# A change to a kernel

A Trainium2 kernel in Tile. Each change is traced through the code before it is run; then its result is given, and at the end why.

## The inputs

From the reference program:

~~~python
D_MODEL = 1024
BATCH = 1
SEQ = 1024
DEPTH = 2
DEC_BATCH = 1
DEC_SEQ = 32
PAST_LEN = 256
CHUNK = 64
N_MIXERS = 2
N_RET_LAYERS = (DEPTH + 1) // 2
N_GLA_LAYERS = DEPTH // 2
RET_HEADS = 4
RET_DK = D_MODEL // RET_HEADS
RET_DV = 2 * D_MODEL // RET_HEADS
RET_QK = RET_HEADS * RET_DK
RET_V = RET_HEADS * RET_DV
ROPE_BASE = 10000.0
GLA_HEADS = 4
GLA_DK = D_MODEL // 2 // GLA_HEADS
GLA_DV = D_MODEL // GLA_HEADS
GLA_QK = GLA_HEADS * GLA_DK
GLA_V = GLA_HEADS * GLA_DV
GLA_GATE_RANK = 16
GLA_TAU = 16.0
D_FF = 2816
CONV_W = 3
EPS = 1e-6
kernel_name = "hybrid_retention_gla_convffn_step"
_drawn_inputs = setup_inputs
def setup_inputs(seed: int = 0) -> dict:
    key = jax.random.key(seed)
    ks = jax.random.split(key, 24)
    nrm = lambda k, shape, s: jax.random.normal(k, shape, dtype=jnp.float32) * s
    D = D_MODEL
    return {
        "x_prompt": nrm(ks[0], (BATCH, SEQ, D), 1.0),
        "x_sample": nrm(ks[1], (DEC_BATCH, DEC_SEQ, D), 1.0),
        "state_ret": nrm(ks[2], (N_RET_LAYERS, DEC_BATCH, RET_HEADS, RET_DK, RET_DV), 0.5),
        "state_gla": nrm(ks[3], (N_GLA_LAYERS, DEC_BATCH, GLA_HEADS, GLA_DK, GLA_DV), 0.5),
        "cache_conv": nrm(ks[4], (DEPTH, DEC_BATCH, CONV_W - 1, 2 * D_FF), 1.0),
        "norm_mix": 1.0 + nrm(ks[5], (DEPTH, D), 0.02),
        "norm_ffn": 1.0 + nrm(ks[6], (DEPTH, D), 0.02),
        "norm_final": 1.0 + nrm(ks[7], (D,), 0.02),
        "ret_w_in": nrm(ks[8], (N_RET_LAYERS, D, 2 * RET_QK + 2 * RET_V), D ** -0.5),
        "ret_gn_g": 1.0 + nrm(ks[9], (N_RET_LAYERS, RET_HEADS, RET_DV), 0.02),
        "ret_w_out": nrm(ks[10], (N_RET_LAYERS, RET_V, D), RET_V ** -0.5),
        "gla_w_in": nrm(ks[11], (N_GLA_LAYERS, D, 2 * GLA_QK + 2 * GLA_V + GLA_GATE_RANK), D ** -0.5),
        "gla_w_a2": nrm(ks[12], (N_GLA_LAYERS, GLA_GATE_RANK, GLA_QK), GLA_GATE_RANK ** -0.5),
        "gla_b_a": nrm(ks[13], (N_GLA_LAYERS, GLA_QK), 0.01),
        "gla_norm_g": 1.0 + nrm(ks[14], (N_GLA_LAYERS, GLA_HEADS, GLA_DV), 0.02),
        "gla_w_out": nrm(ks[15], (N_GLA_LAYERS, GLA_V, D), GLA_V ** -0.5),
        "ffn_w_up": nrm(ks[16], (DEPTH, D, 2 * D_FF), D ** -0.5),
        "ffn_conv_w": nrm(ks[17], (DEPTH, CONV_W, 2 * D_FF), CONV_W ** -0.5),
        "ffn_conv_b": nrm(ks[18], (DEPTH, 2 * D_FF), 0.01),
        "ffn_w_down": nrm(ks[19], (DEPTH, D_FF, D), D_FF ** -0.5),
    }
def setup_inputs(seed=0):
    import zlib
    import numpy as np
    out = dict(_drawn_inputs(seed))
    spreads = {}
    factors = {'norm_final': 2.859,
     'ret_gn_g': 3.52,
     'gla_b_a': 8.0,
     'gla_norm_g': 6.459,
     'ffn_conv_b': 5.482}
    for name, (base, spread) in spreads.items():
        noise = np.random.default_rng([zlib.crc32(name.encode()), seed]).standard_normal(out[name].shape)
        drawn = base * np.exp(spread * noise) if base else spread * noise
        out[name] = __import__('jax').numpy.asarray(drawn.astype(out[name].dtype))
    for name, factor in factors.items():
        out[name] = (out[name] * factor).astype(out[name].dtype)
    return out
~~~

## The kernel

This version passes the check below. Parts that the changes do not touch are left out, as marked.

~~~python
from contextlib import ExitStack
import numpy as np
import concourse.bass as bass
import concourse.tile as tile
from concourse import mybir
from concourse._compat import with_exitstack
F32 = mybir.dt.float32
F32R = mybir.dt.float32r
U32 = mybir.dt.uint32
AF = mybir.ActivationFunctionType
ALU = mybir.AluOpType
PSUM = bass.MemoryType.PSUM
P = 128
D = 1024
KT = 8
TP = 1024
TS = 32
# ... lines 18 to 20 left out
TH = 264
CQ = [(c * TH, TH) for c in range(4)]
CM = [(0, 384), (384, 384), (768, 288)]
RH, RDK, RDV = 4, 256, 512
GH, GDK, GDV = 4, 128, 256
NF = 22
# ... lines 27 to 42 left out
def trunk_kernel(ctx: ExitStack, tc: tile.TileContext, io):
    nc = tc.nc
    V, S, G, PE = nc.vector, nc.scalar, nc.gpsimd, nc.tensor
    def pool(name, bufs=1, **kw):
        return tc.tile_pool(name=name, bufs=bufs, reuse_waits="tile", **kw)
    cp = ctx.enter_context(pool("cp"))
    wp = ctx.enter_context(pool("wp"))
# ... lines 50 to 55 left out
    def order(ins, after):
        tc.add_manual_dep(ins.ins, after.ins.name,
                          mybir.DependencyInfo(mybir.DependencyClass.NoSync,
                                               mybir.DependencyReason.DATA),
                          reason="activation tables")
# ... lines 61 to 74 left out
        return wp.tile([P, D], F32, tag="raw", name=name, bufs=3)
    def w_tile(name):
        return wp.tile([P, D], F32R, tag="w", name=name, bufs=10)
    def load_w(src, dst=None, after=None, queue=nc.sync, raw=None):
        i = uid()
        behind = None
        if raw is None:
            raw = raw_tile(f"raw{i}")
        else:
            raw, behind = raw
        load = queue.dma_start(raw, src)
        if behind is not None:
            order(load, behind)
        hi, lo = dst or (w_tile(f"whi{i}"), w_tile(f"wlo{i}"))
        ins = S.copy(hi, raw), V.tensor_tensor(lo, raw, hi.bitcast(F32), op=ALU.subtract)
        if after is not None:
            for a, b in zip(ins, after):
                if b is not None:
# ... lines 93 to 99 stand in the diff
    def weights(*key, after=None):
        return ahead.pop(key) if key in ahead else load_w(io[key[0]][key[1:]], None, after)
    def proj(ps, w, c0, n):
        hi, lo = w
        for kt in range(KT):
            k = slice(kt * P, kt * P + P)
            rh = xh[:, kt, c0:c0 + n]
            PE.matmul(ps, hi[:, k], rh, start=kt == 0, stop=False)
            PE.matmul(ps, hi[:, k], xl[:, kt, c0:c0 + n], start=False, stop=False)
            mm = PE.matmul(ps, lo[:, k], rh, start=False, stop=kt == KT - 1)
        return mm
    sqb = [2]
    def sumsq(ss, kt, src, n, on_dve=False):
        def square(dst):
            if on_dve:
                V.tensor_tensor(dst, src, src, op=ALU.mult)
            else:
                S.activation(dst, src, AF.Square)
# ... lines 118 to 122 left out
        else:
# ... lines 124 to 126 left out
            eng.tensor_tensor(s_[:, :n], s_[:, :n], sq[:, :n], op=ALU.add)
    def split_x(idx, src, kt, c0, n):
        g = gcol[:, idx, kt:kt + 1]
        ins = S.activation(xh[:, kt, c0:c0 + n], src, AF.Copy, scale=g)
        V.scalar_tensor_tensor(xl[:, kt, c0:c0 + n], src, g, xh[:, kt, c0:c0 + n].bitcast(F32),
# ... lines 132 to 134 left out
    def rsqrt(r_, t_, m_):
# ... lines 136 to 142 left out
        V.tensor_tensor(t_, r_, r_, op=ALU.mult)
        V.scalar_tensor_tensor(t_, t_, -0.5, m_, op0=ALU.mult, op1=ALU.mult)
        return V.scalar_tensor_tensor(r_, t_, 1.5, r_, op0=ALU.add, op1=ALU.mult)
    def rms_a(ss, c, ps, again=False, after=None):
# ... lines 147 to 151 left out
        for m in range(3):
            for s_ in ss:
                mm = PE.matmul(ps[:, m:m + 1], s_[:, m * P:m * P + P], ones[:, 0:1],
                               start=s_ is ss[0], stop=s_ is ss[-1])
                if after is not None:
                    order(mm, after)
# ... lines 158 to 160 left out
        V.tensor_scalar(m_, ps[:, 0:3], 1.0 / D, EPS, op0=ALU.mult, op1=ALU.add)
# ... lines 162 to 166 left out
    def rms_b(dg, c, ps, copy=True):
        c0, n = CM[c]
        mm = PE.matmul(ps[:, :n], ones, dg.rearrange("p m t -> p (m t)")[:, :n], start=True, stop=True)
        if copy:
            S.copy(R[:, c0:c0 + n], ps[:, :n])
        return mm
# ... lines 173 to 180 left out
    joined, row_end = [], []
    def rms_row(ss, c0, n, ps, after=None, join=False):
        i = uid()
        if join:
            joined[:] = [G.tensor_tensor(ss[0][:, :n], ss[0][:, :n], ss[1][:, :n], op=ALU.add)]
            ss = ss[:1]
        ps = ps[:, :n]
        for j, s_ in enumerate(ss):
            mm = PE.matmul(ps, ones, s_[:, :n], start=j == 0, stop=j == len(ss) - 1)
            if not join:
                joined[:] = [mm]
            if after is not None:
                order(mm, after)
# ... lines 194 to 196 left out
        if table[0] is None:
            ins = V.tensor_scalar(m_, ps, 1.0 / D, EPS, op0=ALU.mult, op1=ALU.add)
            rsqrt(r_, t_, m_)
            return ins
        order(S.activation(t_, ps, AF.Ln, scale=1.0 / D, bias=epsc), table[0])
# ... lines 202 to 205 left out
        ins = V.tensor_scalar(m_, ps, 1.0 / D, EPS, op0=ALU.mult, op1=ALU.add)
        V.scalar_tensor_tensor(t_, t_, -0.5, m_, op0=ALU.mult, op1=ALU.mult)
        row_end[:] = [V.scalar_tensor_tensor(r_, t_, 1.5, r_, op0=ALU.add, op1=ALU.mult), squared]
        return ins
    def new_ss(depth=1):
        return [nps[0].tile([P, 384], F32, tag="ss", name=f"ss{uid()}", bufs=2 * depth) for _ in range(2)]
    def sample_x(pl):
        xs = pl.tile([P, KT, P], F32R, tag="xs", name=f"xs{uid()}")
        for j in range(4):
            S.copy(xs[:, :, j * TS:j * TS + TS], (xh if j < 3 else xl)[:, :, TP:T].bitcast(F32))
        return xs
    def value_rows(ps, w, t0, xs, x):
        for kt in range(KT):
            hi, lo = w(kt)
            if t0 < TP:
                ah = x(0, kt, t0)
                PE.matmul(ps, ah, hi, start=kt == 0, stop=False)
                PE.matmul(ps, ah, lo, start=False, stop=False)
                PE.matmul(ps, x(1, kt, t0), hi, start=False, stop=kt == KT - 1)
                continue
            if kt:
                PE.matmul(ps[:3 * TS], xs[:, kt, 0:3 * TS], lo, start=False, stop=False)
            PE.matmul(ps, xs[:, kt], hi, start=kt == 0, stop=kt == KT - 1)
            if kt == 0:
                PE.matmul(ps[:3 * TS], xs[:, kt, 0:3 * TS], lo, start=False, stop=False)
    def stack_left(dst, src, scale):
        a, b, c, d = [dst[j:j + TS] for j in range(0, P, TS)]
        S.activation(a, src, AF.Copy, scale=scale)
        V.scalar_tensor_tensor(b, src, scale, a.bitcast(F32), op0=ALU.mult, op1=ALU.subtract)
        S.activation(c, src, AF.Copy, scale=scale)
        S.activation(d, src, AF.Copy, scale=scale)
    def stack_v(dst, ps, r_):
        l = slice(2 * TS, 3 * TS)
        if r_ is None:
            return S.copy(dst, ps), V.tensor_tensor(dst[l], ps[l], dst[l].bitcast(F32), op=ALU.subtract)
# ... lines 241 to 264 stand in the diff
    def seven(X, wsrc, sm, snap_room, begin, put, first):
        W, unit = {}, {}
        def weight_sums(f, behind=None, mixed=None):
            for _ in weight_steps(f, behind, mixed, False):
                pass
        def weight_steps(f, behind, mixed, late):
            def x_steps(n, behind=None):
                for _ in range(n if mixed else 0):
                    ins = mixed.pop(0)()
                    x_end[0] = ins
                    if behind is not None:
                        order(ins, behind)
            def hold(ins, j):
                if behind is not None:
                    order(ins, behind[j])
            rg, rv = raw_tile(f"rg{uid()}"), raw_tile(f"rv{uid()}")
            for r, s_ in zip((rg, rv), wsrc(f)):
                nc.sync.dma_start(r, s_)
            a, b = slice(0, 512), slice(512, 1024)
            names = ("wgh", "wgl", "wv", "wsh", "wsl", "wth", "wtl")
            if first and f == 0:
                names = ("wgh", "wgl", "wth", "wtl", "wv", "wsh", "wsl")
            tiles = {}
            def tile(name):
                for n in names[len(tiles):names.index(name) + 1]:
                    tiles[n] = w_tile(f"{n}{uid()}")
                return tiles[name]
# ... lines 292 to 331 stand in the diff
            return t
        def product(f, s, i, after):
            m = first.get((f, s), ORD)[i]
            if i == 0:
                unit[f, s] = {}
                begin(f, s)
            d = unit[f, s]
            bank = {1: "a", 6: "a", 7: "a", 2: "b", 4: "b", 5: "c", 3: "c"}[m]
            if m == 4 and first and f == s == 0:
                bank = "d"
            if bank not in d:
                d[bank] = sm("pu")
            ps = d[bank][:, :TH]
            wh, wl = W[f][m]
            x = X[s][m]
            for kt in range(4):
                k = slice(kt * P, kt * P + P)
                mm = PE.matmul(ps, wh[:, k], x[:, 0, kt], start=m in (1, 2, 4, 5) and kt == 0, stop=False,
                               skip_group_check=True)
                if after is not None and kt == 0:
                    order(mm, after)
                PE.matmul(ps, wh[:, k], x[:, 1, kt], start=False, stop=False, skip_group_check=True)
                mm = PE.matmul(ps, wl[:, k], x[:, 0, kt], start=False, stop=kt == 3, skip_group_check=True)
            if m == 1:
                d[1] = snap(ps)
            elif m == 2:
                put(f, 0, s, 0, ALU.add, d[1], ps)
            elif m == 6:
                d[2] = snap(ps)
            elif m == 7:
                d[3] = snap(ps)
                put(f, 1, s, 1, ALU.add, d[3], d["c"])
                if 4 in d:
                    put(f, 1, s, 0, ALU.subtract, d[3], d[4])
            elif m == 4:
                d[4] = ps
                if 3 in d:
# ... lines 369 to 374 stand in the diff
    scr_og = io["scr_og"]
    scr_x = io["scr_x"]
    ident = cp.tile([P, P], F32, tag="ident", name="ident")
    def ones_ident():
        nc.sync.dma_start(ident, io["ident"])
    gk = []
    def gla_constants(gp):
        ba = gp.tile([P, GH], F32, tag="ba", name="ba")
        smask = gp.tile([P, 384], F32, tag="smask", name="smask")
        dmask = gp.tile([P, P], F32, tag="dmask", name="dmask")
        lmask = gp.tile([P, 4, P // 2], U32, tag="lmask", name="lmask")
# ... lines 386 to 394 left out
        S.copy(wa[:, :, 0:16], war)
# ... lines 396 to 398 left out
        S.copy(w2s[0:32], w2r)
        S.copy(w2s[32:64], w2r)
        V.tensor_tensor(w2s[64:96], w2r, w2s[0:32].bitcast(F32), op=ALU.subtract)
    def retention():
        es = ExitStack()
        qkp = es.enter_context(pool("qkp"))
        XP = XA.rearrange("p (c f j k t) -> p c f j k t", c=4, f=2, j=2, k=4)
# ... lines 406 to 428 left out
        for kind in ("s1", "pj", "v1", "o0", "o1", "v0", "s0"):
# ... lines 430 to 432 left out
        def split_state(st):
# ... lines 434 to 436 left out
            S.copy(sh, st)
# ... lines 438 to 440 left out
        def value_weights(h, after=(None, None)):
            dst = [None] * 3 + [[rb.tile([P, D], F32R, tag="wx", name=f"wx{uid()}", bufs=2) for _ in range(2)]]
# ... lines 443 to 446 left out
        for h in range(RH):
            wv, qk = wvs.pop(h), qks.pop(h)
# ... lines 449 to 451 left out
            def before(m):
# ... lines 453 to 482 left out
                else:
                    pl = ra.tile([P, P], F32R, tag="pl", name=f"pl{i}", bufs=2)
                    S.copy(ph, pm)
# ... lines 486 to 507 left out
                while norms and not samp:
                    norms.pop(0)(rsm)
                vh = ra.tile([P, RDV], F32R, tag="vh", name=f"vh{i}", bufs=2)
                if samp:
                    split = stack_v(vh, psv, None)
                else:
                    vl = ra.tile([P, RDV], F32R, tag="vl", name=f"vl{i}", bufs=2)
                    split = (S.copy(vh, psv),
                             V.tensor_tensor(vl, psv, vh.bitcast(F32), op=ALU.subtract))
                if m == 4:
                    if h + 1 < RH:
                        wvs[h + 1] = value_weights(h + 1, split)
                    else:
                        d1s[0].early(0, split)
                if m == 2 and h == 0:
                    for j in range(4):
                        for f in range(2):
                            S.copy(xs[:, 4 * f:4 * f + 4, j * TS:j * TS + TS].rearrange("p k (c t) -> p k c t", c=4),
# ... lines 526 to 528 left out
            def output(ctx):
# ... lines 530 to 533 left out
                if cross:
# ... lines 535 to 537 left out
                    S.copy(qh[:, :, :L], qv[:, :, off:off + L])
# ... lines 539 to 557 left out
                ts = V.tensor_scalar(ab[:L, 0:1], mv[:L, 1:2], rcol[:L, h, 3:4], EPS,
                                     op0=ALU.mult, op1=ALU.add)
# ... lines 560 to 568 left out
                    on = rp.tile([P, RDV], F32, tag="on", name=f"on{i}", bufs=2)
                last_on = S.activation(on[:L], po[:L], AF.Identity, scale=ab[:L, 2:3], bias=ab[:L, 3:4])
                def norm(sm, after=None, i=i, on=on, L=L, t0=t0, h=h, sg=sg, kept=kept):
                    pt = sm(f"pt{i}").rearrange("p (e t) -> p e t", e=4)
                    for e in range(4):
                        PE.transpose(pt[:, e, :L], on[:L, e * P:e * P + P], ident[:L, :L])
                    if kept is not None:
                        hl = kept[:, RDV + 4 * L:RDV + 12 * L].rearrange("p (e j t) -> p e j t", e=4, j=2)
                    else:
                        hl = rp.tile([P, 4, 2, P], F32R, tag="hl", name=f"hl{i}", bufs=1)
                    ot = on.rearrange("p (e t) -> p e t", e=4)
                    gated = V.tensor_tensor(ot[:, :, :L], pt[:, :, :L], sg, op=ALU.mult)
                    if after is not None:
                        order(gated, after)
                    cast = S.copy(hl[:, :, 0, :L], ot[:, :, :L])
                    V.tensor_tensor(hl[:, :, 1, :L], ot[:, :, :L], hl[:, :, 0, :L].bitcast(F32), op=ALU.subtract)
                    a = 0
                    while a < L:
                        c, o = divmod(t0 + a, TH)
                        n = min(L - a, TH - o)
                        nc.sync.dma_start(io["scr_hr"][c, h, :, :, :, o:o + n], hl[:, :, :, a:a + n].bitcast(F32))
                        a += n
                    return cast, gated
                norms.append(norm)
                return last_root, ts, bias
            def update(ctx, after=None):
                nonlocal st
                m, i, t0, L, samp, li, s_in, sg, kept, qv, off, ph, pl, kh, kl, vh, vl = ctx
                old = s_in if samp else st
                pu = pp.tile([P, 2, RDV], F32, tag="pj", name=f"pu{i}")
                if samp:
                    for d in range(2):
                        PE.matmul(pu[:, d], kh[:, d], vh, start=True, stop=True)
                else:
                    for d in range(2):
                        PE.matmul(pu[:, d], kh[:, d], vh, start=True, stop=False)
                        PE.matmul(pu[:, d], kl[:, d], vh, start=False, stop=False)
                        PE.matmul(pu[:, d], kh[:, d], vl, start=False, stop=True)
                sn = rp.tile([P, 2, RDV], F32, tag="S", name=f"Sn{i}", bufs=2)
                if old is not None:
                    ins = V.scalar_tensor_tensor(sn, old, float(GAMMA[h] ** L), pu, op0=ALU.mult, op1=ALU.add)
                    if after is not None:
                        order(ins, after)
                else:
                    ins = S.copy(sn, pu)
                st = sn
                if m >= 7:
                    dst = io["o_ret_p"] if m == 7 else io["o_ret_s"]
                    (nc.sync if h + 1 < RH else G).dma_start(dst[h].rearrange("(d p) e -> p d e", p=P), sn)
                return ins
            for m in range(7):
                ctx = before(m)
                output(ctx)
                update(ctx)
            c7, c8 = before(7), before(8)
            root7, ts7, bias7 = output(c7)
            sn7 = update(c7, ts7 if h + 1 < RH else bias7)
            if h + 1 == RH:
                d1s[0].early(1, (root7, sn7))
            _, _, bias8 = output(c8)
# ... lines 629 to 631 left out
            update(c8, bias8 if h + 1 == RH else None)
# ... lines 633 to 635 left out
    def ret_in(XP, qk_tile, cs, decays):
# ... lines 637 to 643 left out
        def sm(name):
            return pp.tile([P, 512], F32, tag="ps", name=f"{name}{uid()}", bufs=8)
        first = ExitStack()
        spare = first.enter_context(pool("sp", side="right")).tile([P, 24 * TH], F32, tag="sp", name="sp")
        xr = [a[:, o * TH:(o + 8) * TH].rearrange("p (k t) -> p k t", k=KT)
              for a, o in ((spare, 0), (AR, 0), (AR, 8), (AR, 16))]
        X = [{1: XP[:, 2 * s, 0], 2: XP[:, 2 * s, 1], 5: XP[:, 2 * s + 1, 0], 3: XP[:, 2 * s + 1, 1]}
             for s in range(2)]
        def more(s, tile_):
            X[s].update(zip((6, 7, 4), [tile_[:, o * 8 * TH:(o + 1) * 8 * TH].rearrange(
# ... lines 654 to 657 left out
        def fetch(c, per, k0=0, k1=KT):
            for kt in range(k0, k1, per):
                nc.sync.dma_start(xr[c][:, kt:kt + per], io["xP"][:, c, kt:kt + per])
        w0 = {}
        def pair(kt, c, after):
            a = xr[c][:, kt:kt + 2]
# ... lines 664 to 677 left out
            return (S.copy(h, xr[c][:, kt:kt + 2]),
                    V.tensor_tensor(l_, xr[c][:, kt:kt + 2], h.bitcast(F32), op=ALU.subtract))
        XU = XC[:, :16 * TH].rearrange("p (f j k t) -> p f j k t", f=2, j=2, k=4)
        def loose(kt):
            h, l_ = [XU[:, kt // 4, j, kt % 4] for j in range(2)]
            g = gcol[:, 0, kt:kt + 1]
            S.activation(h, xr[0][:, kt], AF.Copy, scale=g)
            V.scalar_tensor_tensor(l_, xr[0][:, kt], g, h.bitcast(F32), op0=ALU.mult, op1=ALU.subtract)
# ... lines 686 to 688 left out
        def fetch_rows(c):
            home = cs if c == 0 else spare[:, (8 + c % 2 * 8) * TH:]
# ... lines 691 to 693 left out
        def row(c, xms, after, behind=None):
            n = 3 if xms is not None else 2
            at = 2 * turn.index(c) + 1
            j0 = at + 2 - n
            for j in range(n):
                src, L = (xm[c][:, j + 2 - n], P) if n == 2 or j else (xms[:TS], TS)
# ... lines 700 to 706 left out
            for j, (o, k, L, i0) in enumerate(((0, at, P, 0), (P, at + 1, P, 0), (2 * P, 0, TS, 8 * c))):
                n = P if L == P else 8
                mm = PE.matmul(ps[:, o:o + n], rr[:L, 2, k:k + 1].to_broadcast([L, P]), ident[:L, i0:i0 + n],
# ... lines 710 to 714 left out
        def parts(c, after=None):
# ... lines 716 to 719 left out
        def plain(j, c, ds=(0, 1), after=None):
            for d in ds:
                ps = sm("pj")[:, :TH]
                hi, lo = w0[2 * j + d]
# ... lines 724 to 727 left out
                for n, (kt, w, i) in enumerate(terms):
                    mm = PE.matmul(ps, w[:, kt * P:kt * P + P], xs[:, kt // 4, i, kt % 4],
# ... lines 730 to 739 left out
        held, last = [], []
# ... lines 741 to 747 left out
        def sums(s):
            x1, x2 = xr[2 * s], xr[2 * s + 1]
# ... lines 750 to 755 left out
        U = {}
# ... lines 757 to 784 left out
        weight_sums, product, weight_steps = seven(X, wsrc, sm, lambda: room("sn"), begin, put, {})
# ... lines 786 to 788 left out
        for _ in range(12):
# ... lines 790 to 802 left out
        mm = plain(0, 0)
        mm, _ = row(1, xms, mm)
        fetch_rows(0)
        end = parts(1)
        plain(1, 0, after=mm)
# ... lines 808 to 813 left out
        before = end[0]
        mm, _ = row(2, None, plain(1, 1, (0,)))
        mm, _ = row(0, None, plain(1, 1, (1,), mm), before)
# ... lines 817 to 822 left out
        mm, _ = row(3, None, plain(0, 2), end[0])
        parts(0, end)
        plain(1, 2, after=mm)
# ... lines 826 to 838 left out
        seq = [(9.15 if k == 6 else k if k < 9 else max(k, 11 + 0.78 * (k - 9)), 0, k) for k in range(n)]
        seq += [(max(k + 3.5, 8.5 + 0.6 * k), 1, k) for k in range(n)]
        for _, s, k in sorted(seq):
# ... lines 842 to 870 left out
    def gla(closers):
# ... lines 872 to 920 left out
        def weigh(h, c, bqk):
            b, q, k = bqk
            c0, n = CM[c]
            X = {}
# ... lines 925 to 961 left out
        def scores(h, c, w):
            q, k, X, qh, ql, kd, eL = w
# ... lines 964 to 1016 left out
        def mix(h, c, u, late):
# ... lines 1018 to 1033 left out
            def split_state(st, tag):
                sh = g2.tile([P, GDV], F32R, tag=f"gSh{tag}", name=f"gSh{uid()}", bufs=1 if tag else 2)
                sl = g2.tile([P, GDV], F32R, tag=f"gSl{tag}", name=f"gSl{uid()}", bufs=1)
                S.copy(sh, st)
# ... lines 1038 to 1061 left out
            def attend(mi):
# ... lines 1063 to 1077 left out
                if cross:
                    V.scalar_tensor_tensor(sn, st, eL[:, mi:mi + 1], pu, op0=ALU.mult, op1=ALU.add)
                else:
                    S.copy(sn, pu)
# ... lines 1082 to 1097 left out
                S.copy(oraw[:L, mi], po[:L])
            value(0)
            value(1)
            late()
# ... lines 1102 to 1106 left out
            def scaled():
                for m0, m1, L in groups:
# ... lines 1109 to 1111 left out
                    ins = V.tensor_scalar(m_, ss[:L, m0:m1, 0], 1.0 / GDV, EPS, op0=ALU.mult, op1=ALU.add)
# ... lines 1113 to 1118 left out
                    V.scalar_tensor_tensor(r_, t_, 1.5, r_, op0=ALU.add, op1=ALU.mult)
                    for mi in range(m0, m1):
                        V.tensor_scalar(oraw[:L, mi], oraw[:L, mi], ss[:L, mi, 2:3], None, op0=ALU.mult)
            def store(lv, room):
                for e in range(2):
# ... lines 1124 to 1127 left out
                    S.copy(ot[:, :n], pt.rearrange("p m i -> p (m i)")[:, :n])
# ... lines 1129 to 1135 left out
        def gates_in(c):
# ... lines 1137 to 1143 left out
            S.copy(asb[0:32, c0:c0 + n], ar[:, :n])
            S.copy(asb[64:96, c0:c0 + n], ar[:, :n])
# ... lines 1146 to 1161 left out
        def late(store):
            return lambda: store and store[1](lv, lambda: t384(g2, "ot"))
        for i, u in enumerate(units):
# ... lines 1165 to 1172 left out
            store = mix(*u, sc, late(store))
# ... lines 1174 to 1177 left out
        tails.append(lambda sm: store[1](sm, lambda: w_tile(f"ot{uid()}").bitcast(F32)))
# ... lines 1179 to 1181 left out
    def run_tails(sm):
        while tails:
            tails.pop()(sm)
    def later(todo, k):
        for _ in range(min(k, len(todo))):
            todo.pop(0)()
    class Down:
        def __init__(self, nk, wsrc, hsrc, chunks, res, sm, keep, hold):
            self.nk, self.wsrc, self.hsrc, self.chunks, self.res, self.sm = nk, wsrc, hsrc, chunks, res, sm
            self.hw = max(n for _, n in chunks)
# ... lines 1192 to 1194 left out
            self.put = self.rm = self.asked = self.spare = self.gated = None
            self.loads, self.steps, self.last_mm, self.by_tile = 0, [], None, 1
        def early(self, kt, after=None):
# ... lines 1198 to 1207 left out
            S.copy(h[:, :n], hr)
# ... lines 1209 to 1216 left out
        def load(self, c, kt):
# ... lines 1218 to 1220 left out
            w = self.kept.get(kt)
            if w is None:
# ... lines 1223 to 1228 left out
                if self.put is not None:
# ... lines 1230 to 1232 left out
                    if self.spare is not None and self.loads % 4 == 3:
                        raw = self.spare[:, :D], self.steps[-5]
                elif self.spare is not None and kt in range(2, 7):
# ... lines 1236 to 1246 left out
            S.copy(hh[:, :n], hr)
            V.tensor_tensor(hl[:, :n], hr, hh[:, :n].bitcast(F32), op=ALU.subtract)
            self.ops[c, kt] = w, (hh, hl)
        def run(self, room, evict, norm_a, norm_b, done, nxt=(), nxt_sums=lambda: None, pre=None):
            self.room = room
            nk, sm, keep = self.nk, self.sm, self.keep
            todo, ss, last = [], None, None
            rows = [room("xr")[:, :KT * n].rearrange("p (k t) -> p k t", k=KT) for _, n in self.chunks]
# ... lines 1255 to 1257 left out
            for c, (c0, n) in enumerate(self.chunks):
                xr = self.xr = rows[c]
                late = nk == 16
                if c and not late:
# ... lines 1262 to 1266 left out
                kts = self.kts.get(c, kts)
                for k, (_, end) in self.homes.items():
                    if c > end:
                        self.kept.pop(k, None)
                J = self.hold
                ps, dg = {}, [None]
                def mm(i, nt):
                    if nt not in ps:
                        ps[nt] = sm("pd")
# ... lines 1276 to 1280 left out
                    self.last_mm = PE.matmul(o, w[1][:, k], h[0][:, :n], start=False, stop=i == nk - 1)
                for i, kt in enumerate(kts):
                    self.load(c, kt)
                    self.steps.append(self.last_mm)
                    ask = []
                    if self.gsrc and c + 1 < len(self.chunks):
                        ask = list(dict.fromkeys(k // 4 for k in self.kts.get(c + 1, range(nk))))
                    if ask and i == nk - 3:
                        self.group(c + 1, ask[0])
                    if c == 0 and i == 3:
                        run_tails(sm)
                        if not late:
                            residual(c)
                    if late and i == 8 and c < 3:
                        order(residual(c), self.steps[-1])
                    if late and i == 1 and c == 2:
                        order(residual(3), self.steps[-1])
                    if c == len(self.chunks) - 1 and i == nk - 3:
                        preload(*nxt)
                    if c == 0 and i < 2 and self.banks:
                        if i == 0:
                            left = sm("pt")
                            ps.update({nt: sm("pd") for nt in range(KT - 1)})
                            continue
                        for nts in self.banks:
                            for k in range(2):
                                for nt in nts:
                                    mm(k, nt)
                            if left is not None:
                                self.gated = tails.pop()(lambda name: left)
# ... lines 1311 to 1314 left out
                    if prev is None or i > J:
                        m = self.by_tile if c == len(self.chunks) - 1 else 1
                        for nt in range(KT):
                            for i2 in range(nk - m, nk) if i == nk - 1 else [i] if i < nk - m else []:
                                mm(i2, nt)
                        if c == len(self.chunks) - 1 and i == nk - 3 and self.stay:
                            nxt_sums()
                        if i == nk - 1:
                            if ask:
                                self.group(c + 1, ask[1])
                            for nt in range(KT):
                                self.put, self.count = evict(c, nt, xr[:, nt], ps[nt][:, :n], ss), 0
                        later(todo, 2 if nk > 8 else 3)
                        continue
                    later(todo, 2 if nk > 8 else 3)
                    if i < J:
                        for nt in range(KT - 1):
                            mm(i, nt)
                        if i == J - 1:
                            dg[0] = self.rm = norm_a(c - 1, prev)
                            if pre is not None:
                                pre(last)
                    else:
                        first = 5 if norm_b else 6 if J < 4 else 3
                        for nt in range(first):
                            mm(i, nt)
                        if norm_b:
                            norm_b(c - 1, dg[0])
                        for k in range(J):
                            mm(k, KT - 1)
                        for nt in range(first, KT):
                            mm(i, nt)
                        todo.extend(done(c - 1, last))
                last = xr
            return ss, todo, xr
    def ffn_up(l, X, fc, sm):
        cw, cc, cst, room = fc
        U, last_put = {}, [None]
        def put(f, j, s, half, op, t, b):
            u = U[f][:, j]
            t0 = (2 * s + half) * TH
            parts = [(2 + t0, 0, TH)] if t0 + TH <= TP else [(2 + t0, 0, TP - t0), (TP + 4, TP - t0, TS)]
            for d, o, n in parts:
                last_put[0] = V.tensor_tensor(u[:, d:d + n], t[:, o:o + n], b[:, o:o + n], op=op)
        def begin(f, s):
            if s == 0:
                U[f] = room("u").rearrange("p (j t) -> p j t", j=2)
                if f:
                    edges(f)
        def edges(f):
            u = U[f]
            ins = [G.memset(u[:, :, 0:2], 0.0)]
            ins += [G.tensor_copy(u[:, j, TP + 2:TP + 4], cc[:, j * NF + f]) for j in range(2)]
# ... lines 1368 to 1374 stand in the diff
            for j in range(2):
                nt = j * NF + f
                uj, cj = u[:, j], c[:, j]
                G.tensor_copy(cst[:, nt, 0:2], uj[:, TP:TP + 2])
                G.tensor_copy(cst[:, nt, 2:4], uj[:, T + 2:T + 4])
                S.activation(cj, uj[:, 2:T + 4], AF.Identity, scale=cw[:, nt, 2:3], bias=cw[:, nt, 3:4])
                V.scalar_tensor_tensor(cj, uj[:, 1:T + 3], cw[:, nt, 1:2], cj, op0=ALU.mult, op1=ALU.add)
                V.scalar_tensor_tensor(cj, uj[:, 0:T + 2], cw[:, nt, 0:1], cj, op0=ALU.mult, op1=ALU.add)
                if j == 0:
                    order(silu(cj), last_r[0])
# ... lines 1385 to 1409 stand in the diff
        return lambda: weight_sums(0), go
    def rooms(**rings):
        at = dict.fromkeys(rings, 0)
        def room(name):
            home, offs, size = rings[name]
            o = offs[at[name] % len(offs)]
            at[name] += 1
            return home[:, o:o + size]
        return room
    def ring(o, size, bufs, home):
        return home, [o + i * size for i in range(bufs)], size
    def second(l, scr, wg, wo, gncol, ntile, nxt):
# ... lines 1422 to 1427 left out
        def sm(name):
# ... lines 1429 to 1438 left out
        XH = ex.enter_context(pool(f"xh{l}")).tile([P, 16 * TH], F32R, tag="XH", name=f"XH{l}")
        XB = ex.enter_context(pool(f"xb{l}")).tile([P, 32 * TH], F32R, tag="XB", name=f"XB{l}")
        if wg:
# ... lines 1442 to 1445 left out
            d1s[l].groups.update({(0, q): h for q, h in enumerate(hg)})
            for f in range(ntile):
# ... lines 1448 to 1450 left out
                for c, (c0, n) in enumerate(CH):
                    ps = sm("pg")
                    proj(ps[:, :n], w, c0, n)
                    V.tensor_tensor(sg[:, c0:c0 + n], ps[:, :n], R[:, c0:c0 + n], op=ALU.mult)
                run_tails(sm)
# ... lines 1456 to 1459 left out
                for h, l_, v in ((hg[f // 4][:, f % 4, 0], hg[f // 4][:, f % 4, 1], sv[:, 0]),
                                 (t[:, :, 0], t[:, :, 1], sv[:, 1:])):
                    S.copy(h, v)
# ... lines 1463 to 1465 left out
        down = Down(NF, lambda k: io["w_down"][l, k], lambda k: scr_h[k], CM, scr_x, sm, range(6, 9), 3)
        with ex:
            X = x_room([(XB, 0), (XB, 1), (XB, 2), (XB, 3), (XH, 0), (XH, 1)])
            rest = rooms(xr=(AR, [16 * TH, 24 * TH, 8 * TH, 0], 8 * TH), kw=ring(8 * TH, 2 * D, 3, XB),
# ... lines 1470 to 1473 left out
            def evict(c, nt, a, ps, ss):
                ins = V.tensor_tensor(a, a, ps, op=ALU.add)
                sumsq(ss, nt, a, TH)
                c0, n = CQ[c]
                if nt % 2:
                    def store(x=d1.xr, behind=d1.asked):
                        order(G.dma_start(scr_x[:, nt - 1:nt + 1, c0:c0 + n], x[:, nt - 1:nt + 1]), behind)
# ... lines 1481 to 1483 left out
                        stores.append(store)
                return ins
            def norm(c, ss, after=None):
                ins = rms_row(ss, *CQ[c], sm("pn"), after, c < 3)
                stores.pop()(behind=joined[0])
                return ins
            first, stores = [], []
            def pre(xr, dst=None):
                for kt in range(KT):
                    ins = S.activation((xr if dst is None else dst)[:, kt], xr[:, kt], AF.Copy,
# ... lines 1494 to 1500 stand in the diff
                        a = xr[:, k:k + 4]
                        ins = V.tensor_tensor(a, a, R[:, c0:c0 + n].unsqueeze(1).to_broadcast([P, 4, n]), op=ALU.mult)
                        if behind is not None:
                            order(ins, behind)
                    return run
                if c % 2 == 0:
# ... lines 1507 to 1513 stand in the diff
            if l == 0:
                d1.homes = {k: (XA[:, o * 8 * TH:], 1) for k, o in ((3, 2), (8, 3), (9, 4), (10, 5), (11, 6))}
                d1.homes.update({2: (XA[:, 7 * 8 * TH:], 2), 4: (XB, 2)})
                d1.spare = HR
            uroom = rooms(u=(AR, [16 * TH, 16 * TH + 2 * (T + 4)], 2 * (T + 4)), sn=ring(0, TH, 6, HR),
                          c=ring(0, 2 * (T + 2), 1, AR))
            sums, go = ffn_up(l, X, (cw, cc, cst, uroom), sm)
            ss, todo, xr = d1.run(droom, evict, norm, None, done, (), sums, pre)
# ... lines 1522 to 1528 stand in the diff
                if name == "kw":
                    v = dp.tile([P, 2, D], F32R, tag="kw", name=f"kw{uid()}", bufs=3)
                    return v[:, 0], v[:, 1]
                if name in ("hh", "hl"):
                    return dp.tile([P, 384], F32R, tag=name, name=f"{name}{uid()}", bufs=6)
                return rest(name)
            return room
        if last:
            ln_exp_table(last_silu[0])
            with pool("db") as dp:
                final_phase(down, second_room(dp), sm)
# ... lines 1540 to 1546 left out
        held = []
        with pool("db") as dp:
            def evict(c, nt, a, ps, ss):
                c0, n = CM[c]
                V.tensor_tensor(a, a, ps, op=ALU.add)
# ... lines 1552 to 1556 left out
                while held and (c < 2 or nt == KT - 1):
                    held.pop(0)()
            ss, todo, xr = down.run(second_room(dp), evict,
                                    lambda c, ss: rms_a(ss, c, sm("pn")), lambda c, dg: rms_b(dg, c, sm("pr")),
                                    lambda c, xr: [], nxt)
        def tail(sm):
            rms_b(rms_a(ss, 2, sm("pn"), True), 2, sm("pr"))
# ... lines 1564 to 1568 left out
    def final_phase(down, room, sm):
# ... lines 1570 to 1572 left out
        def evict(c, nt, a, ps, ss):
            V.tensor_tensor(a, a, ps, op=ALU.add)
# ... lines 1575 to 1582 left out
            if 0 < nt < KT - 2:
                V.tensor_tensor(squares[0], squares[0], sq, op=ALU.add)
            if nt < KT - 2:
                scale_g(a, nt)
        def norm(c, ss):
            rms_row(ss, *CM[c], sm("pn"), None, c < 2)
        def scale(c, xr, kt, m=2):
            c0, n = CM[c]
            a = xr[:, kt:kt + m]
            V.tensor_tensor(a, a, R[:, c0:c0 + n].unsqueeze(1).to_broadcast([P, m, n]), op=ALU.mult)
            (S if c == 2 and kt % 4 else nc.sync).dma_start(io["o_y"][:, kt:kt + m, c0:c0 + n], a)
        def done(c, xr):
            return [lambda kt=kt: scale(c, xr, kt) for kt in range(0, KT, 2)]
        down.by_tile = 3
        ss, todo, xr = down.run(room, evict, norm, None, done)
        norm(2, squares[0:1] + squares[6:])
        for nt in range(KT - 2, KT):
            order(scale_g(xr[:, nt], nt), row_end[1])
        for kt, m in ((0, 2), (2, 2), (4, 2), (6, 1), (7, 1)):
            scale(2, xr, kt, m)
# ... lines 1603 to 1616 left out
def _constants():
# ... lines 1618 to 1641 left out
    sm = np.ones((P, 384), f)
    sm[:, ::P] = 0.0
    c["smask"] = sm
    return c
def _layout(inp):
# ... lines 1647 to 1682 left out
    d["w_up"] = np.stack([ktiles(a["ffn_w_up"][l]) for l in range(2)])
    d["w_down"] = asc(a["ffn_w_down"].reshape(2, NF, P, D))
# ... lines 1685 to 1687 left out
    d.update(_constants())
# ... lines 1689 to 1697 left out
_SCRATCH = {"scr_hg": (3, 2, P, 4, 2, TH), "scr_x5": (2, P, 2, 4, TH), "scr_q": (RH - 1, 4, P, 2, 2, TH), "scr_sg": (16, P, T),
            "scr_hr": (4, RH, P, 4, 2, TH), "scr_og": (8, P, T), "scr_h": (NF, P, T), "scr_x": (P, KT, T)}
def kernel(**inputs):
# ... lines 1701 to 1704 left out
    io = {}
    for name, a in arrays.items():
        io[name] = nc.dram_tensor(name, a.shape, mybir.dt.from_np(a.dtype), kind="ExternalInput").ap()
    for name, shape in _OUTS.items():
        io[name] = nc.dram_tensor(name, shape, F32, kind="ExternalOutput").ap()
    for name, shape in _SCRATCH.items():
        io[name] = nc.dram_tensor(name, shape, F32, kind="Internal").ap()
# ... lines 1712 to 1726 left out
~~~

## The check

Each version is built for the chip and then run in the instruction-level simulator with its race detector on. The run must end, and the outputs must be finite and agree with the reference within bounds. A version can fail by a data race, a semaphore race, a deadlock, NaN or inf, wrong values, a read of memory that it has not written, or a refusal by the build. The simulator fills memory that was never written with NaN and refuses most reads of bytes that still belong to an earlier tile. Tile gives a tile its slot at its first write; tiles of one tag take their slots in the order in which the code first writes them, while other ready work may be reordered; a deadlock over slots is found when the kernel is built. The race detector takes semaphore waits and drains, with what follows from them, as order. Queue order serves between TensorE's matmuls and transposes, except in the row-tile case below; on another engine it does not order a compute instruction's write after an earlier compute instruction's read, whatever the distance. It also counts as data races, when nothing orders them, two engines on one PSUM bank and 32-partition quadrant, reads included; two matmuls from different row tiles of one tiling mode into one bank and quadrant; and two Pool instructions in which different Q7 cores both read or both write the same 16 partitions, the cores being counted from each operand's start partition. A wait on an engine's compute instruction covers its earlier compute instructions. Most reads of SBUF or PSUM bytes last written under another tensor's name are refused, padding included.

## Change 1, to the kernel above

~~~diff
--- before.py
+++ after.py
@@ -93,7 +93,7 @@
                     order(a, b)
         return hi, lo
     ahead, x_end, split_last, puts, turn_after = {}, [None], [None], [], []
-    puts_after, wsl_last, behind = [None], [None], {}
+    puts_after, wsl_last, behind, x_cast, split_cast = [None], [None], {}, [None], [None]
     def preload(*keys):
         for k in keys:
             ahead[k] = load_w(io[k[0]][k[1:]])
@@ -241,24 +241,28 @@
         S.activation(dst, ps, AF.Copy, scale=r_)
         V.scalar_tensor_tensor(dst[l], ps[l], r_[l], dst[l].bitcast(F32), op0=ALU.mult, op1=ALU.subtract)
     ORD = (1, 2, 6, 5, 7, 4, 3)
-    FIRST = {(0, 1): (1, 2, 5, 6, 7, 4, 3), (1, 0): (1, 2, 6, 4, 5, 7, 3)}
+    FIRST = {(0, 1): (1, 2, 5, 6, 7, 3, 4), (1, 0): (1, 2, 6, 4, 5, 7, 3)}
     def x_room(XB):
         sz = 8 * TH
         rooms = [XA[:, o * sz:(o + 1) * sz] for o in range(8)] + [b[:, o * sz:(o + 1) * sz] for b, o in XB]
         rooms = [r.rearrange("p (j k t) -> p j k t", j=2, k=4) for r in rooms]
         return [dict(zip(ORD, rooms[7 * s:7 * s + 7])) for s in range(2)]
-    def x_sums(X, x1, x2, plain=True):
+    def x_sums(X, x1, x2, plain=True, spare=None):
         lo, hi = slice(0, 4), slice(4, 8)
         b11, b21, b12, b22 = x1[:, lo], x1[:, hi], x2 and x2[:, lo], x2 and x2[:, hi]
         def split(o, v):
             def run():
-                S.copy(X[o][:, 0], v)
+                x_cast[0] = S.copy(X[o][:, 0], v)
                 return V.tensor_tensor(X[o][:, 1], v, X[o][:, 0].bitcast(F32), op=ALU.subtract)
             return run
         def minus(d, a, b):
             return lambda: V.tensor_tensor(d, a, b, op=ALU.subtract)
         if x2 is None:
             return [split(1, b11), split(2, b21)]
+        if spare is not None:
+            return ([minus(b12, b12, b11), split(5, b12)],
+                    [minus(spare, b22, b12), split(6, spare), minus(b11, spare, b11), split(7, b11),
+                     minus(b21, spare, b21), split(4, b21), split(3, b22)])
         return ([minus(b12, b12, b11), split(5, b12)],
                 [split(3, b22)][:plain] + [minus(b22, b22, b12), split(6, b22),
                  minus(b11, b22, b11), split(7, b11), minus(b21, b22, b21), split(4, b21)])
@@ -292,40 +296,44 @@
             split_end, cast = [None], [None]
             def split(src, name):
                 h, l_ = tile(name + "h"), tile(name + "l")
-                cast[0] = S.copy(h, src)
+                cast[0] = split_cast[0] = S.copy(h, src)
                 split_end[0] = split_last[0] = V.tensor_tensor(l_, src, h.bitcast(F32), op=ALU.subtract)
                 return h, l_
             g = split(rg, "wg")
             W[f] = {1: (g[0][:, a], g[1][:, a]), 2: (g[0][:, b], g[1][:, b])}
-            if late:
+            if late is True:
                 yield
                 order(V.tensor_tensor(rv[:, a], rv[:, a], rv[:, b], op=ALU.add), puts[-1])
             else:
                 x_steps(3)
-                V.tensor_tensor(rv[:, a], rv[:, a], rv[:, b], op=ALU.add)
+                ins = V.tensor_tensor(rv[:, a], rv[:, a], rv[:, b], op=ALU.add)
+                if behind is not None and len(behind) > 2:
+                    order(ins, behind[2])
             V.tensor_tensor(rg[:, a], rv[:, a], rg[:, a], op=ALU.subtract)
             ins = V.tensor_tensor(rg[:, b], rg[:, b], rg[:, a], op=ALU.subtract)
             hold(ins, 0)
-            if late:
+            if late is True:
                 split_last[0] = ins
                 yield
             v = tile("wv")
-            if mixed is not None or late:
+            if mixed is not None or late is True:
                 s2 = split(rg, "ws")
                 last_r[0], wsl_last[0] = cast[0], split_last[0]
-                if late:
+                if late is True:
                     order(split_last[0], puts[-1])
             hold(S.copy(v[:, a], rv[:, b]), 1)
             V.tensor_tensor(v[:, b], rv[:, b], v[:, a].bitcast(F32), op=ALU.subtract)
             ins = V.tensor_tensor(rv[:, b], rv[:, b], rg[:, a], op=ALU.subtract)
             x_steps(1, ins)
-            if mixed is None and not late:
+            if mixed is None and late is not True:
                 s2 = split(rg, "ws")
+            W[f].update({6: (s2[0][:, a], s2[1][:, a]), 3: (s2[0][:, b], s2[1][:, b]), 4: (v[:, a], v[:, b])})
+            if late == "wt":
+                tile("wtl")
+                yield
             s1 = split(rv, "wt")
             x_steps(4, split_end[0])
-            W[f].update({6: (s2[0][:, a], s2[1][:, a]), 3: (s2[0][:, b], s2[1][:, b]),
-                         5: (s1[0][:, a], s1[1][:, a]), 7: (s1[0][:, b], s1[1][:, b]),
-                         4: (v[:, a], v[:, b])})
+            W[f].update({5: (s1[0][:, a], s1[1][:, a]), 7: (s1[0][:, b], s1[1][:, b])})
         def snap(b):
             t = snap_room()
             S.copy(t, b)
@@ -369,6 +377,7 @@
                     put(f, 1, s, 0, ALU.subtract, d[3], ps)
             elif m == 3:
                 put(f, 0, s, 1, ALU.add, d[2], ps)
+            if i == 6:
                 del unit[f, s]
             return mm
         return weight_sums, product, weight_steps
@@ -1368,7 +1377,7 @@
             if f < 2:
                 for k in ins:
                     order(k, joined[0])
-        weight_sums, product, _ = seven(X, lambda f: (io["w_up"][l, f], io["w_up"][l, NF + f]), sm,
+        weight_sums, product, weight_steps = seven(X, lambda f: (io["w_up"][l, f], io["w_up"][l, NF + f]), sm,
                                      lambda: room("sn"), begin, put, FIRST)
         def conv(f):
             u, c = U.pop(f), room("c").rearrange("p (j t) -> p j t", j=2)
@@ -1385,25 +1394,39 @@
             V.tensor_tensor(c[:, 0], c[:, 0], c[:, 1], op=ALU.mult)
             nc.sync.dma_start(scr_h[f, :, 0:TP], c[:, 0, 0:TP])
             nc.sync.dma_start(scr_h[f, :, TP:T], c[:, 0, TP + 2:T + 2])
-        seq = [(k, 0, k) for k in range(7 * NF)]
+        seq = [(k + 0.35 * (k == 10), 0, k) for k in range(7 * NF)]
         seq += [(k + 7.1 if k < 2 else 9.9 + 0.1 * k if k < 7 else max(k + 3.5, 7.3 + 0.6 * k), 1, k)
                 for k in range(7 * NF)]
+        at = {(0, 1, 6): (0, 1, 5), (1, 0, 3): (0, 1, 4), (1, 0, 4): (0, 1, 6), (1, 0, 5): (0, 1, 6), (2, 0, 0): (1, 0, 4)}
         def go(todo, early, after):
+            ends = {}
             for n, (_, s, k) in enumerate(sorted(seq)):
                 f, i = divmod(k, 7)
                 if s == 0 and i == 2 and 0 < f < NF - 1:
-                    weight_sums(f + 1)
+                    weight_sums(f + 1, (lo, row_end[1], lo) if f == 1 else None)
                 if s == 0 and f == NF - 1 and i in (3, 6):
                     early(i // 6)
-                mm = product(f, s, i, after)
+                mm = product(f, s, i, ends.get(at.get((f, s, i)), after))
                 after = None
+                ends[f, s, i] = mm
                 if n == 3:
                     todo.pop(0)(mm)
-                    weight_sums(1, row_end)
                     edges(0)
                 if n == 4:
                     todo.pop(0)(last_put[0])
-                    later(todo, len(todo))
+                    later(todo, 4)
+                    lo = todo.pop(0)()
+                    steps = weight_steps(1, (lo, row_end[1]), None, "wt")
+                    next(steps)
+                    later(todo, 2)
+                if (f, s, i) == (0, 1, 1):
+                    order(todo.pop(0)(), last_put[0])
+                if (f, s, i) == (0, 1, 4):
+                    lo, hi = todo.pop(0)(), x_cast[0]
+                    order(todo.pop(0)(), last_put[0])
+                    next(steps, None)
+                    order(split_last[0], lo)
+                    order(split_cast[0], hi)
                 if s == 1 and i == 6:
                     conv(f)
             nc.sync.dma_start(io["o_conv"][l], cst)
@@ -1494,7 +1517,7 @@
                                        scale=gcol[:, idx, kt:kt + 1])
                     if dst is None:
                         order(ins, last_r[0])
-            def done(c, xr):
+            def done(c, xr, spare=None):
                 c0, n = CQ[c]
                 def scale(k):
                     def run(behind=None):
@@ -1507,7 +1530,7 @@
                     first.append(xr)
                     a, b = x_sums(X[c // 2], xr, None)
                     return [scale(0), a, scale(4), b]
-                a, b = x_sums(X[c // 2], first[-1], xr)
+                a, b = x_sums(X[c // 2], first[-1], xr, True, spare)
                 return [scale(0)] + a + [scale(4)] + b
             d1 = d1s[l]
             d1.sm = sm
@@ -1522,7 +1545,7 @@
             later(todo, len(todo))
             o = 16 * TH + 2 * (T + 4)
             gx = AR[:, o:o + 8 * TH].rearrange("p (k t) -> p k t", k=KT)
-            go([lambda after: (norm(3, ss, after), pre(xr, gx))] + done(3, gx), down.early, d1.last_mm)
+            go([lambda after: (norm(3, ss, after), pre(xr, gx))] + done(3, gx, xr[:, 0:4]), down.early, d1.last_mm)
         def second_room(dp):
             rest = rooms(xr=ring(0, KT * 384, 2, AR), hr=ring(0, 384, 4, HR), sq=ring(KT * 768, 384, 6, AR))
             def room(name):
~~~

### Trace

1. Hunks in order.
 - `x_cast`, `split_cast`: Python holders for instructions.
 - `FIRST[(0,1)]` becomes (1,2,5,6,7,3,4); `x_sums` gains `spare`, which replaces the in-place differences on `b22` and moves `split(3, b22)` to the end.
 - `weight_steps`: `late` may be "wt". The generator then stops before the `wt` split. Tags touched are `w` (10 slots) and `raw` (3 slots).
 - `product`: `del unit` moves to `i == 6`.
 - `ffn_up`: `weight_steps` is kept, `seq` shifts k=10, and `go` spreads the `todo` list and the `wt` split of f=1 over later products.
 - `done` takes `spare`, and the last call passes `xr[:, 0:4]`.

2. Product order. For (0,1), m=5 opens bank c with start, m=7 puts `d[3]` with c (p5 only), and m=3 then adds into c and puts `d[2]`. The old order also read c at m=7 before m=3. m=4 comes last, in bank b, with start at kt=0; b's earlier content was read at m=2. At m=4, `if 3 in d` is true, since m=7 set it, so the subtract is issued there. `del unit` at i=6 follows the last use in each of the three orders. This closes.

3. Issue order from `seq`. s=0 sits at k (k=10 at 10.35). s=1 sits at 7.1, 8.1, then 10.1, 10.2, 10.3, 10.4, 10.5, then 11.5 (k=7), 12.1 (k=8). Sorted:
 - n=0..6: (0,0,0..6); n=7: (1,0,0); n=8: (0,1,0); n=9: (1,0,1); n=10: (0,1,1); n=11: (1,0,2)
 - n=12..14: (0,1,2..4); n=15: (1,0,3); n=16, 17: (0,1,5..6); n=18: (1,0,4); n=19: (1,1,0); later (1,1,1).

4. The `todo` list after the norm lambda has 11 items: scale0, b12 minus, split5, scale4, spare minus, split6, b11 minus, split7, b21 minus, split4, split3. At n=4: one, then four, then `lo` = split6, then two (b11 minus, split7). At n=10: b21 minus. At n=14: split4, split3. The total is 1+4+1+2+1+2 = 11, so the list empties exactly.

5. Is `spare` free? `xr` for chunk 3 is at AR offset 0 from `[16 * TH, 24 * TH, 8 * TH, 0]`. `pre(xr, gx)` copies it out at n=3, and `norm` traces the last store there too. The next writer of that range is room "c" in `conv(0)` after n=17. The spare steps are traced at n=4, so Tile orders them by access. This closes.

6. Does `gx` survive until split3? `gx` starts at `16 * TH + 2 * (T + 4)` in AR, which is exactly the second "u" offset, hence U[1]. `begin(1,0)` runs at n=7 and calls `edges(1)`: `G.memset(u[:, :, 0:2], 0.0)` writes relative elements 0:2 and 1060:1062. `b22 = gx[:, 4:8]` covers relative 1056..2111, so two of its columns become zero. The copies of `cc` also land at 1060+1026 = 2086, 2087, inside `b22`. `split(3, b22)` is traced at n=14, after those writes.

 Tile therefore makes split3 read them; there is no race, but X[1][3] is wrong in two columns of kt 4 and two of kt 7. The put of (1,0,1) at n=9 covers relative 2..265, in `b12`, whose readers were all traced at n=4. This is a wrong-value fault that follows if the kernel builds: those four tokens lose or swap 128 of 1024 inputs to product 3 for every f.

7. Raw slots. f=1's `rv` stays live to n=14. `weight_sums(2)` at n=11 needs `rg` and `rv`. f=1's `rg` is finished once the `ws` split is done at n=4. Three slots hold f1 rv, f2 rg and f2 rv, so this closes.

8. The `w` slots. A slot goes to a tile at its first write, and first writes of a tag follow code order. `tile("wtl")` before the yield only makes the objects; `wth` and `wtl` of f=1 are first written by `s1 = split(rv, "wt")` when `next(steps, None)` runs at n=14. Code order of first writes:
 - f0: 7 tiles (1..7).
 - f1 at n=4: wgh, wgl, wv, wsh, wsl (8..12).
 - f2 at n=11: `if s == 0 and i == 2 and 0 < f < NF - 1` holds for (1,0,2), and `weight_sums(f + 1, ...)` runs to its end: 7 tiles (13..19).
 - f1 at n=14: wth, wtl (20, 21).

9. Can tiles 20 and 21 be written in time? With 10 slots, tile 21 needs 11 earlier tiles released. f0 releases wg after (0,1,1), wt after (0,1,4), ws after (0,1,5), and wv after (0,1,6): seven tiles, admitting tiles 1..17. Tiles 18 and 19 are f2's wth and wtl, and they need f1 or f2 tiles released.

 The earliest of those are f1's wgh and wgl, whose last readers are m=1 and m=2 of (1,1,0) and (1,1,1). f1's ws and wv are read by (1,1,*) as well, and f2's by (2,*,*).

10. Who comes first? (1,0,4) at n=18 is m=5 of `FIRST[(1,0)]` and reads `W[1][5]`, tiles 20 and 21. Those wait behind 18 and 19, which wait for (1,1,1). (1,1,0) and (1,1,1) are traced at n=19 and later, after (1,0,4).

11. Could the scheduler let TensorE take (1,1,0) and (1,1,1) early? Their banks come from `sm("pu")`. (1,0,4) is the first write of bank "c" of (1,0), and (1,1,0) opens bank "a" of (1,1) after it in the code. If both draw on one tag, the first-write order forbids the swap. The body of this `sm` is left out, so the tag is not seen, though one helper with one name points to a single tag. The cycle is then: (1,0,4) needs f1 wt; f1 wt comes after f2 wt in the tag; f2 wt needs f1 wg released; that needs (1,1,1), behind (1,0,4).

12. Did the old version have this? It called `weight_sums(1, row_end)` whole at n=3, so f1's 7 tiles were written before f2's. f1's wt were then tiles 13 and 14, needing only four f0 releases. The split generator is what moves them behind f2.

13. Other orders. `order(split_last[0], lo)`, `order(split_cast[0], hi)`, the `at` pairs and `hold` all point to earlier-traced instructions. The `at` lookups name products already run: (0,1,5) for (0,1,6), (0,1,4) for (1,0,3), (0,1,6) for (1,0,4). No cycle comes from these.

14. Weighing. Two faults stand. The slot cycle over tag `w` is met when the kernel is built, ahead of any values. The `edges(1)` overwrite of `gx` would give wrong values if the build went through. The forecast is a deadlock first, with wrong values as the fallback.

Verdict before the run: it deadlocks (chance of passing: 4 in 100).

### Result

The version deadlocked.

~~~text
DeadlockException: Deadlock detected!
Tile wth502_9837 (needed by I-9839, InstTensorCopy from kernel.py::299) is waiting for a slot of tag 'w' of pool 'wp' (bufs=10); all of that tag's slots are held by wgh483_9711, wgh497_9822, wgl484_9712, wgl498_9823, wsh486_9722, wsh500_9833, wsl487_9723, wsl501_9834, wv485_9718, wv499_9829.
Tile rv512_10109 (needed by I-10111, InstDMACopy from kernel.py::286) is waiting for a slot of tag 'raw' of pool 'wp' (bufs=3); all of that tag's slots are held by rg511_10108, rv482_9708, rv496_9819.
If the tiles on a line above must be live at the same time, raise bufs= for their tag or give some of them another tag.
  line 1735, in kernel: with tile.TileContext(nc) as tc:
~~~

## Trying a fix

Steps 8 to 10 found this deadlock: `wth502` is f2's `wth`, tile 18, and the ten holders are f1's five (483 to 487) and f2's five (497 to 501). `weight_sums(2)` must follow f1's `wt` split. Step 6's `edges(1)` overwrite needs mending too.

~~~diff
--- before.py
+++ after.py
@@ -1369,5 +1369,5 @@
             if s == 0:
                 U[f] = room("u").rearrange("p (j t) -> p j t", j=2)
-                if f:
+                if f > 1:
                     edges(f)
         def edges(f):
@@ -1403,6 +1403,6 @@
             for n, (_, s, k) in enumerate(sorted(seq)):
                 f, i = divmod(k, 7)
-                if s == 0 and i == 2 and 0 < f < NF - 1:
-                    weight_sums(f + 1, (lo, row_end[1], lo) if f == 1 else None)
+                if s == 0 and i == 2 and 1 < f < NF - 1:
+                    weight_sums(f + 1)
                 if s == 0 and f == NF - 1 and i in (3, 6):
                     early(i // 6)
@@ -1425,7 +1425,9 @@
                     lo, hi = todo.pop(0)(), x_cast[0]
                     order(todo.pop(0)(), last_put[0])
+                    edges(1)
                     next(steps, None)
                     order(split_last[0], lo)
                     order(split_cast[0], hi)
+                    weight_sums(2, (lo, row_end[1], lo))
                 if s == 1 and i == 6:
                     conv(f)
~~~

f1's `wt` become tiles 13 and 14 and need four f0 releases, complete after (0,1,4), before (1,0,4) reads them. f2's tiles 15 to 21 wait for the rest of f0 and then f1, as before the change. `edges(1)` now follows `split(3, b22)` and precedes `conv(1)`. The remaining risk is an ordering edge or slot in left-out lines, or a fault that the early deadlock hid. Chance of passing: 84 in 100.

The patched version passed the check.

The run confirms that the build finishes and the outputs agree; the patched version was not run on a chip. The patch cures the slot deadlock for the check. It gives up the early start of f2's sums, now held behind split4 instead of split6. Resuming f1's split before (1,0,2) would also fit the slot order, but gives up that delay. No run tested the `edges(1)` hunks alone.

## Why change 1 failed

The check's text decides it: tiles of one tag are first written in code order, and `tile("wtl")` writes nothing. Before the change, f1's whole set was written in one call, so f2's could not come between its parts.

The second fault, untested alone, follows Tile's program order: a read traced after an overlapping write gets the written values. Before the change, `todo` was empty before `edges(1)`.

On a chip. The build stops while the instructions are being ordered, so no program exists and nothing reaches a chip.

The trace in hindsight. The forecast was right. Steps 8 to 10 decided it, and their numbering fits the message. Step 6 has one false number, "128 of 1024 inputs to product 3": `for kt in range(4)` contracts 512. Step 11 rested on the left-out body of `sm` for (1,1,0) and (1,1,1) standing behind (1,0,4); the message does not name those products, and the passing run does not settle it. Step 5 took chunk 3's home from `rest`, while `d1.run` uses the left-out `droom`. Its sentence that the spare steps are traced at n=4 is false for the last one: `minus(b21, spare, b21)` reads `spare` and is popped at n=10, as step 4 counts, which is still before `conv(0)`. Step 7's count of three live raw tiles holds, and the reported `raw` wait is downstream. Step 6's second fault was never run without the deadlock. The patched version lacks it: `if f > 1:` and `edges(1)` after split3 hold those writes back until `gx` has been read.

To carry over. When a tile-filling step is split so that its tail is emitted later, recount the tag's first writes in code order: no later tiles of the tag may be first written between the head and the tail if a slot that they or the tail need is freed only by work that stands behind a reader of the tail. Check also that no bytes which the delayed steps still read are written by a new writer in between.
